# A change to a kernel

A Trainium2 kernel in Tile. Each change is traced through the code before it is run; then its result is given, and at the end why.

## The inputs

From the reference program:

~~~python
D_MODEL = 1024
BATCH = 1
SEQ = 512
DEPTH = 2
DEEPNORM_ALPHA = (2.0 * DEPTH) ** 0.25
DEEPNORM_BETA = (8.0 * DEPTH) ** -0.25
LN_EPS = 1e-5
N_ATTN_HEADS = 8
REL_BUCKETS = 32
REL_MAX_DIST = 2048
A_HEADS = 8
A_HEAD_DIM = D_MODEL // 16
A_WIDTH = A_HEADS * A_HEAD_DIM
A_PATTERNS = ((128, 1), (512, 4), (2048, 16))
A_BLOCK = 128
B_HEADS = 4
B_HEAD_DIM = D_MODEL // 8
B_WIDTH = B_HEADS * B_HEAD_DIM
B_CHUNK = 128
B_CONV = 4
AB_AQ = 0
AB_AK = AB_AQ + A_WIDTH
AB_AV = AB_AK + A_WIDTH
AB_BQ = AB_AV + A_WIDTH
AB_BK = AB_BQ + B_WIDTH
AB_BV = AB_BK + B_WIDTH
AB_BO = AB_BV + B_WIDTH
AB_BI = AB_BO + B_WIDTH
AB_BF = AB_BI + B_HEADS
AB_PROJ = AB_BF + B_HEADS
AB_MIX = A_WIDTH + B_WIDTH
C_HEADS = 8
C_GROUPS = 2
C_HPG = C_HEADS // C_GROUPS
C_HEAD_DIM = D_MODEL // 8
C_WIDTH = C_HEADS * C_HEAD_DIM
CMP_BLOCK = 32
CMP_STRIDE = 16
CMP_HIDDEN = 256
SLC_BLOCK = 64
SLC_TOP_N = 16
WIN = 512
C_QBLOCK = 64
C_OFF_KV = C_WIDTH
C_PROJ = C_OFF_GATE + 3 * C_HEADS
~~~

The reference program's inputs, by name, type and shape:

~~~text
x: float32 [1, 512, 1024]
rel_bias: float32 [32, 8]
ln_g: float32 [2, 2, 1024]
ln_b: float32 [2, 2, 1024]
ab_w_in: float32 [1, 1024, 3592]
ab_gate_b: float32 [1, 8]
ab_conv: float32 [1, 4, 1024]
ab_head_norm: float32 [1, 512]
ab_w_out: float32 [1, 1024, 1024]
c_w_in: float32 [1, 1024, 2584]
c_gate_b: float32 [1, 24]
c_cmp_pos: float32 [1, 2, 32, 128]
c_cmp_w1: float32 [1, 2, 4096, 256]
c_cmp_w2: float32 [1, 2, 256, 128]
c_w_out: float32 [1, 1024, 1024]
moe_wr_g: float32 [2, 1024, 4]
moe_br_g: float32 [2, 4]
moe_wr_e: float32 [2, 4, 1024, 4]
moe_br_e: float32 [2, 4, 4]
moe_w_gate: float32 [2, 16, 1024, 512]
moe_w_up: float32 [2, 16, 1024, 512]
moe_w_down: float32 [2, 16, 512, 1024]
~~~

## The kernel

This version passes the check below. Parts that the changes do not touch are left out, as marked.

~~~python
import math
from contextlib import ExitStack
import concourse.bass as bass
import concourse.tile as tile
from concourse import mybir
from concourse._compat import with_exitstack
F32 = mybir.dt.float32
F32R = mybir.dt.float32r
BF16 = mybir.dt.bfloat16
I32 = mybir.dt.int32
AF = mybir.ActivationFunctionType
OP = mybir.AluOpType
AX = mybir.AxisListType
ORDERED = (mybir.EngineType.PE, mybir.EngineType.Activation, mybir.EngineType.DVE)
PSUM = bass.MemoryType.PSUM
DRAM = bass.MemoryType.DRAM
S, D, P = 512, 1024, 128
NB = S // P
KT = D // P
E, H = 16, 512
# ... lines 21 to 23 left out
NY = 640
OOB = 2048.0
POFF = [0, 128, 384, 768]
RING, RA, SPLITS = 9, 4, 4
def view(ap, offset, dims):
    return bass.AP(tensor=ap.tensor, offset=ap.offset + offset, ap=dims)
def mid(ap, n):
    return ap[:, None, :].to_broadcast([ap.shape[0], n, ap.shape[1]])
def last(ap, n):
    return ap.unsqueeze(len(ap.shape)).to_broadcast(list(ap.shape) + [n])
class Stream:
    def __init__(self, k):
        self.k = k
# ... lines 37 to 59 stand in the diff
        r = self.raw[n][q]
        if engine is k.nc.vector:
            engine.tensor_copy(h, r)
        else:
            k.nc.scalar.copy(h, r)
        self.parts[n, q] = (h, None)
    def low(self, n, q, engine=None):
        h = self.parts[n, q][0]
        lo = self.k.split.tile([P, 1024], F32R, name="sl")
        self.parts[n, q] = (h, lo)
        r = self.raw[n][q]
        (engine or self.k.nc.vector).tensor_tensor(lo, r, h.bitcast(F32), op=OP.subtract)
    def split(self, n, q):
        if n < len(self.chunks) and (n, q) not in self.parts:
            self.high(n, q)
            self.low(n, q)
# ... lines 76 to 83 left out
def rsqrt(k, v, n, tag):
    nc = k.nc
    y = k.small.tile([P, n], F32, name=tag + "y", bufs=2)
# ... lines 87 to 91 left out
def ln_stats(k, x, st=None):
    nc = k.nc
    if st is None:
        st = k.small.tile([P, 2, 6], F32, name="lnst", bufs=2)
        for w in range(2):
            nc.vector.bn_stats(st[:, w], x[w])
    mv = k.small.tile([P, 2], F32, name="lnmv", bufs=2)
    nc.vector.bn_aggr(mv, st.rearrange("p a b -> p (a b)"))
    r = k.small.tile([P, 1], F32, name="lnr", bufs=2)
    nc.scalar.activation(r, mv[:, 1:2], AF.Sqrt, bias=k.eps)
    return mv, r
def ln_alone(k, x, t, gb, mv, r):
    nc = k.nc
    for w in range(2):
        c = slice(w * 512, w * 512 + 512)
        nc.vector.scalar_tensor_tensor(t[:, c], x[w], mv[:, 0:1], gb[:, 0, c], op0=OP.subtract, op1=OP.mult)
        if w == 0:
            nc.vector.reciprocal(r, r)
        nc.vector.scalar_tensor_tensor(t[:, c], t[:, c], r, gb[:, 1, c], op0=OP.mult, op1=OP.add)
def ln_scale(k, x, t, mv, r, shared=False):
# ... lines 112 to 115 left out
    b = k.small.tile([P, 1], F32, name="lnb", bufs=2)
# ... lines 117 to 119 left out
def ln_affine(k, t, gb, shared=False):
    nc = k.nc
    c = [slice(w * 512, w * 512 + 512) for w in range(2)]
# ... lines 123 to 127 left out
class InOrder:
    def __init__(self, k, engines=ORDERED):
        self.k = k
        self.before = {}
# ... lines 132 to 135 left out
    def __exit__(self, *exc):
# ... lines 137 to 139 left out
        def follow(i, name):
            k.tc.add_manual_dep(i, name, info, reason="issue order")
# ... lines 142 to 150 left out
def bank(k, name):
    return k.ps.tile([P, 512], F32, name=name, bufs={"acc": 2, "s": 2, "pt": 2, "x": 1, "o": 1}[name])
def sbank(k):
    k.turn = (k.turn + 1) % 3
    return bank(k, "x" if k.turn == 2 else "s")
def weights_blocks(k, n, xh, xl, evac):
    nc, st = k.nc, k.stream
    ps = {}
    def step(eb, part):
        if part == 0:
            ps[eb] = bank(k, "acc")
        for q in (2 * part, 2 * part + 1):
            h, lo = st.get(n, q)
            for j in range(2):
                kt = 2 * q + j
# ... lines 166 to 172 left out
def tokens_blocks(k, n, xh, xl, evac):
    nc, st = k.nc, k.stream
    def step(tb):
        ps = bank(k, "acc")
        c = slice(tb * P, tb * P + P)
        for q in range(4):
            h, lo = st.get(n, q)
            for j in range(2):
                kt = 2 * q + j
# ... lines 182 to 195 left out
        ps = bank(k, "acc")
# ... lines 197 to 206 left out
        ps = [bank(k, "acc") for _ in range(2)]
# ... lines 208 to 232 left out
def out_second(k, n, yh, yl, tt, which, moe):
    nc = k.nc
    gb = k.s["a"].tile([P, 2, D], F32, name="s")
    nc.gpsimd.dma_start(gb, view(k.gb, which * 2 * D, [[0, P], [D, 2], [1, D]]))
    rows = [tt[tb // 2][:, tb % 2] for tb in range(NB)]
# ... lines 238 to 246 left out
        for tb in range(NB + 1):
# ... lines 248 to 276 left out
    ps = bank(k, "acc")
    for kt in range(KT):
# ... lines 279 to 293 left out
def turned(k, Pt, kb):
    nc = k.nc
    n = 512 - P * kb
    pp = bank(k, "pt")
    for i in range(kb, NB):
        nc.tensor.transpose(pp[:, P * (i - kb):P * (i - kb) + P], Pt[:, POFF[i] + P * kb:POFF[i] + P * kb + P], k.ident)
    pt = k.w2.tile([P, 512], F32, name="w2k")
# ... lines 301 to 324 left out
    t = k.rawA.tile([P, 2, 4, S], F32R, name="raw")
# ... lines 326 to 349 left out
        pp = k.ps.tile([P, 4, P], F32, name="pt", bufs=2)
# ... lines 351 to 355 left out
def mixer_ab(k, a, moe, prefetch):
    nc, st = k.nc, k.stream
    small = k.small
    ch = k.ch_ab
    def slot(n, shape=(P, 4, S), dtype=F32):
        return k.s[n].tile(list(shape), dtype, name="s")
    for n in ch[0:2]:
        t = k.rawA.tile([P, 4096], F32, name="raw")
        st.raw[n] = [t[:, q * 1024:(q + 1) * 1024] for q in range(4)]
# ... lines 365 to 402 left out
    with InOrder(k):
        for q in range(4):
# ... lines 405 to 411 left out
            for lo_first in range(3):
                for j in range(2):
                    kt = 2 * q + j
# ... lines 415 to 450 left out
    pc = k.ps.tile([P, 2, NB, 4], F32, name="pt", bufs=2)
    for tb in range(NB):
# ... lines 453 to 484 left out
        for tb in range(NB):
# ... lines 486 to 508 left out
        for tb in range(NB):
# ... lines 510 to 515 left out
        pp = k.ps.tile([P, 4, P], F32, name="pt", bufs=2)
# ... lines 517 to 533 left out
    for tb in range(NB):
# ... lines 535 to 538 left out
    class Unit:
# ... lines 540 to 550 left out
        def turn(self, kb):
# ... lines 552 to 572 left out
def mixer_c(k, a, xs, pre, vv, moe, prefetch):
    nc, st = k.nc, k.stream
    small = k.small
    ch = k.ch_c
    XH = [xs[kt // 4][0][:, kt % 4] for kt in range(KT)]
    XL = [xs[kt // 4][1][:, kt % 4] for kt in range(KT)]
    def slot(n, shape=(P, 4, S), dtype=F32):
# ... lines 580 to 600 left out
    pg = k.ps.tile([P, NB, 24], F32, name="pt", bufs=2)
    for tb in range(NB):
# ... lines 603 to 623 left out
        ps = bank(k, "acc")
# ... lines 625 to 637 left out
        pf = k.ps.tile([P, 2, 64], F32, name="pt", bufs=2)
# ... lines 639 to 676 left out
    class Unit:
# ... lines 678 to 707 left out
        def turn(self, kb):
# ... lines 709 to 715 left out
            pt = k.w2.tile([P, 512], F32, name="w2k")
            nc.scalar.copy(pt[:31], pp[:31])
            return pt
        def times(self, kb, pt):
# ... lines 720 to 726 left out
            elif self.br == 0:
                nc.tensor.matmul(o, vc[:, self.g], pt[:31], start=False, stop=False)
        def end(self):
# ... lines 730 to 736 left out
            nc.scalar.copy(y[0][:, self.h % 4], o)
# ... lines 738 to 742 left out
    out_second(k, ch[10], [yx[0][:, j] for j in range(4)], [yx[1][:, j] for j in range(4)], tt, 2, moe)
class Moe:
    def __init__(self, k, a, layer):
        self.k, self.a, self.layer = k, a, layer
        nc = k.nc
        self.h = k.hmid[layer]
        self.acc = k.hacc[layer]
        self.last = 3 * E - 2 + layer
        self.wr = k.keep.tile([P, KT, 20], F32, name="wr")
        nc.gpsimd.dma_start(self.wr, a["wr"][layer])
        self.br = k.keep.tile([P, 20], F32, name="br")
        nc.gpsimd.dma_start(self.br, view(a["br"], layer * 20, [[0, P], [1, 20]]))
        self.lg = k.keep.tile([P, NB, 5, 4], F32, name="lg")
        self.pay = k.keep.tile([P, NB, 16, 4], F32R, name="rpay")
        for tb in range(NB):
            nc.gpsimd.tensor_copy(self.pay[:, tb, :, 0:2], k.tok[:, tb:tb + 1, None].to_broadcast([P, 16, 2]))
    def prepare(self):
        k, nc = self.k, self.k.nc
        gbt = k.small.tile([P, 2, KT], F32, name="gbt")
        nc.gpsimd.dma_start(gbt, self.a["gbt"][2 * self.layer])
        pb = bank(k, "o")
        for kt in range(KT):
            nc.tensor.matmul(pb[:, :20], gbt[:, 1, kt:kt + 1].to_broadcast([P, P]), self.wr[:, kt], start=kt == 0,
                             stop=kt == KT - 1)
        nc.vector.tensor_tensor(self.br, self.br, pb[:, :20], op=OP.add)
        nc.vector.tensor_tensor(self.wr, self.wr, last(gbt[:, 0], 20), op=OP.mult)
    def turn(self, tb, t):
        k = self.k
        if tb == 0:
            self.hT = k.s["b"].tile([P, 2, KT, P], F32, name="s")
        hT = self.hT[:, tb % 2]
        transposed(k, t, (hT[:, 0:4], hT[:, 4:8]))
    def logits(self, tb):
        k, nc = self.k, self.k.nc
        pl = bank(k, "ox"[tb % 2])
        for kt in range(KT):
            nc.tensor.matmul(pl[:, :20], self.hT[:, tb % 2, kt], self.wr[:, kt], start=kt == 0, stop=kt == KT - 1)
        nc.vector.tensor_tensor(self.lg[:, tb].rearrange("p a b -> p (a b)"), pl[:, :20], self.br, op=OP.add)
    def save(self, tb, t):
        self.k.nc.sync.dma_start(self.h[tb * P:(tb + 1) * P, :], t)
    def scaled(self, tb, t):
        k, nc = self.k, self.k.nc
        if tb % 2 == 0:
            self.ha = k.s["c"].tile([P, 2, D], F32, name="s")
        nc.scalar.activation(self.ha[:, tb % 2], t, AF.Copy, scale=ALPHA)
        nc.sync.dma_start(self.acc[tb * P:(tb + 1) * P, :], self.ha[:, tb % 2])
    def route(self):
        k, nc = self.k, self.k.nc
# ... lines 791 to 797 stand in the diff
            n = 4 - d
            below, above = (beats[:, :, i:i + 5 * (n - 1) + 1:5] for i in (4 * d, d))
            nc.vector.tensor_tensor(below, v[:, :, 0:n], v[:, :, d:4], op=OP.is_ge)
            nc.vector.tensor_tensor(above, v[:, :, d:4], v[:, :, 0:n], op=OP.is_gt)
        rank = sm.tile([P, NB, 5, 4], F32, name="rank")
        nc.vector.tensor_reduce(rank.rearrange("p t g e -> p (t g) e"),
                                beats.rearrange("p a (i j) -> p a i j", i=4), axis=AX.X, op=OP.add)
        ohg = sm.tile([P, NB, 4], F32, name="ohg")
        nc.vector.tensor_scalar(ohg, rank[:, :, 0], 0.5, None, op0=OP.is_lt)
# ... lines 807 to 809 left out
        pp = k.ps.tile([P, 8, 16], F32, name="pt", bufs=2)
        for tb in range(NB):
# ... lines 812 to 814 left out
        for tb in range(NB):
            nc.tensor.matmul(pp[:, 4], k.ones, A[:, tb], start=tb == 0, stop=tb == NB - 1)
        self.pos = k.keep.tile([P, NB, 16], F32, name="rpos")
        nc.vector.tensor_tensor(self.pos, pp[:, 0:4], A, op=OP.mult)
        self.cnt = k.keep.tile([P, 16], I32, name="rcnt")
        flags = k.keep.tile([P, 4], I32, name="rfl")
        ox = self.ox.rearrange("p a b -> p (a b)")
        over = ox[:, 124:188].rearrange("p (a e) -> p a e", a=4)
        def later():
            nc.vector.tensor_copy(self.cnt, pp[:, 4])
            for i, most in enumerate((P, P // 2, P // 4, 3 * P // 4)):
                nc.vector.scalar_tensor_tensor(over[:, i], pp[:, 4], float(most), k.pow2, op0=OP.is_gt, op1=OP.mult)
            nc.vector.tensor_reduce(ox[:, 0:4], over, axis=AX.X, op=OP.add)
            nc.vector.tensor_copy(flags, ox[:, 0:4])
# ... lines 829 to 835 stand in the diff
            self.bit = {}
            m = ox[:, 16:36].rearrange("p (t g) -> p t g", t=NB)
            nc.vector.tensor_reduce(m, self.lg, axis=AX.X, op=OP.max)
            ex = ox[:, 36:116].rearrange("p (t g e) -> p t g e", t=NB, g=5)
            nc.vector.tensor_tensor(ex, self.lg, last(m, 4), op=OP.subtract)
            return lambda: weights(ex)
        def weights(ex):
            nc.scalar.activation(ex, ex, AF.Exp)
            self.wt = k.keep.tile([P, NB, 16], F32, name="rwt")
            wg = self.wt.rearrange("p t (g e) -> p t g e", g=4)
            nc.vector.tensor_tensor(wg, ex[:, :, 1:5], Ag, op=OP.mult)
            w = ox[:, 116:124].rearrange("p (a t) -> p a t", a=2)
            nc.vector.tensor_reduce(w[:, 0], ex[:, :, 0], axis=AX.X, op=OP.add)
            nc.vector.tensor_reduce(w[:, 1], self.wt, axis=AX.X, op=OP.add)
            nc.vector.tensor_tensor(w[:, 0], w[:, 0], w[:, 1], op=OP.mult)
            nc.vector.reciprocal(w[:, 0], w[:, 0])
            nc.vector.tensor_tensor(self.wt, self.wt, last(w[:, 0], 16), op=OP.mult)
            hi, lo = self.pay[:, :, :, 2], self.pay[:, :, :, 3]
# ... lines 854 to 885 stand in the diff
                                            bounds_check=S - 1, oob_is_err=False)
    def scatter(self, y, idx):
        return self.k.nc.gpsimd.indirect_dma_start(
            out=self.acc, out_offset=bass.IndirectOffsetOnAxis(ap=idx, axis=0), in_=y, in_offset=None,
            bounds_check=S - 1, oob_is_err=False, compute_op=OP.add)
    def more_than(self, engine, i, e):
        if (engine, i, e) not in self.bit:
            self.bit[engine, i, e] = self.k.nc.snap((self.many[engine, i] >> e) & 1)
        return self.bit[engine, i, e] > 0
    def by_size(self, engine, e, f):
        most, half = (self.more_than(engine, i, e) for i in (1, 2))
        with self.k.tc.If(most) as c:
            f(1)
        with c.Else():
            with self.k.tc.If(half) as d:
                f(2)
            with d.Else():
                f(4)
    def by_count(self, e, move):
        most, half, whole = (self.more_than(mybir.EngineType.Pool, i, e) for i in (1, 2, 3))
        with self.k.tc.If(most) as c:
            with self.k.tc.If(whole) as d:
                move(slice(0, P))
            with d.Else():
                move(slice(0, 3 * P // 4))
        with c.Else():
            with self.k.tc.If(half) as d:
                move(slice(0, P // 2))
            with d.Else():
                move(slice(0, P // 4))
    def blocks(self, name):
        return bank(self.k, name).rearrange("p (a b) -> p a b", a=4)
    def turn_rows(self, x, name="pt"):
        px = [self.blocks(name) for _ in range(2)]
# ... lines 920 to 927 stand in the diff
                few()
    def keep_halves(self, e, x, px):
        nc = self.k.nc
        def high():
            for j in range(2):
                nc.scalar.copy(x[1][:, 4 * j:4 * j + 4], px[j])
        def low():
# ... lines 935 to 942 stand in the diff
        raw = {kt: chunk[kt // 2][:, kt % 2 * 512:kt % 2 * 512 + 512] for kt in blocks}
        def high():
            for kt in blocks:
                nc.scalar.copy(t[kt][:, 0], raw[kt])
# ... lines 947 to 954 stand in the diff
        self.k.nc.vector.tensor_copy(x[:, 4:8], px[1])
    def up(self, ps, x, chunk, n, blocks, t=None):
        m, wide = P // n, 512 // n
        if t and n == 1:
            for kt in blocks:
                mm3(self.k.nc, ps, x[1][:, kt], x[2][:, kt], t[kt][:, 0], t[kt][:, 1], kt == 0, kt == KT - 1)
            return
        if t:
            x = x[0]
        for kt in blocks:
            for i in range(n):
# ... lines 966 to 971 stand in the diff
    def hidden(self, s, ps, weight, n):
        r, c = slice(0, P if n == 1 else P // 2), slice(0, 512 // max(n, 2))
        u = ps[:, 256:512] if n == 1 else ps[P // 2:, c]
        self.k.nc.vector.scalar_tensor_tensor(s[r, c], s[r, c], weight[r], u, op0=OP.mult, op1=OP.mult)
    def turn_hidden(self, pp, s, n):
        r = P if n == 1 else P // 2
        for b in range(2):
# ... lines 979 to 989 stand in the diff
    def results(self, y, py, n, half):
        nc = self.k.nc
        m = P // n
        for i in range(half * max(n, 2) // 2, (half + 1) * max(n, 2) // 2):
            wide = 1024 // max(n, 2)
            x = py[i] if n == 1 else py[0][i * m:(i + 1) * m, 0:wide]
            c = y[0:m, i * wide:(i + 1) * wide]
            if half:
                nc.vector.tensor_copy(c, x)
            else:
                nc.scalar.copy(c, x)
    def table(self):
        k, nc = self.k, self.k.nc
        self.less = k.moe.tile([P, P], BF16, name="less", bufs=1)
        nc.gpsimd.memset(self.less, 0.0)
        nc.gpsimd.memset(self.less[:, 32:64], -32.0)
    def fetch_beyond(self, e):
        pool = mybir.EngineType.Pool
        idx = self.got[e, 1][0]
        over = self.more_than(pool, 0, e)
        with self.k.tc.If(over):
            c = self.k.nc.values_load(self.cnt[0:1, e:e + 1], engines=(pool,), min_val=0, max_val=S)
            self.by_rest(c, lambda n: self.fetch(self.go[0:P // n], idx[0:P // n]))
    def by_rest(self, c, f):
        with self.k.tc.If(c > P + P // 2) as i:
            f(1)
        with i.Else():
            with self.k.tc.If(c > P + P // 4) as i:
# ... lines 1018 to 1068 stand in the diff
        elif m % RING >= RA and self.last + m % RING - RA < 3 * E:
            self.load(self.last + m % RING - RA)
    def run(self, following, finish):
        k, nc, st = self.k, self.k.nc, self.k.stream
        ch = k.ch_moe[self.layer]
# ... lines 1074 to 1108 stand in the diff
            weights()
# ... lines 1110 to 1126 stand in the diff
        s = [k.moe.tile([P, 256], F32, name="hs", bufs=2) for _ in range(2)]
        h = k.moe.tile([P, 4, P], F32, name="hm", bufs=1)
        pp = {}
        def gate(f):
            self.by_size(act, e, lambda n: self.gate(s[f], ps[f], n))
            self.by_size(dve, e, lambda n: self.hidden(s[f], ps[f], weight, n))
        def split(f, j):
            m = e + f // 2
            if m < E:
                ch = st.raw[k.ch_moe[self.layer][3 * m + f % 2]]
                self.parts[m, f % 2, j] = self.halve(m, ch, range(4 * j, 4 * j + 4))
        def up(f, j):
            return lambda n: self.up(ps[f], x, w[f], n, range(4 * j, 4 * j + 4), self.parts[e, f, j])
        def lows(*parts):
# ... lines 1141 to 1151 stand in the diff
                    hot(0)
                find(n)
                if n < 3:
                    hot(n + 1)
                if n == 0:
                    self.fetch_beyond(0)
                if n == 2:
                    fetch(2)
        if e == 0:
            split(0, 0)
        self.by_size(pe, e, up(0, 0))
        split(0, 1)
# ... lines 1164 to 1170 stand in the diff
        gate(0)
        self.by_size(pe, e, up(1, 0))
        split(1, 1)
        first(1)
        pp = self.blocks("x")
        self.by_size(pe, e, lambda n: (self.turn_hidden(pp, s[0], n), up(1, 1)(n)))
# ... lines 1177 to 1195 stand in the diff
        if final:
            lows(2, 4)
        if not final:
            turn(e + 1)
        split(2, 0)
        self.by_size(pe, e, lambda n: self.down(py, h, w[2], n, range(2, 4)))
        self.reload(3 * e + 2)
        if not final:
            keep(e + 1)
        self.by_size(act, e, lambda n: self.results(y, py, n, 0))
        self.by_size(dve, e, lambda n: self.results(y, py, n, 1))
        if e + 3 < E:
# ... lines 1208 to 1213 stand in the diff
        if e == E - 2:
            self.accs = k.rawA.tile([P, NB, D], F32, name="raw")
            for f in following:
                st.load(f, k.rawA)
            self.t = k.rawA.tile([P, 4096], F32R, name="raw")
            pp = bank(k, "pt")
            for tb in range(NB):
                nc.tensor.transpose(pp[:, tb * P:tb * P + P], oh[E - 1][:, tb].bitcast(F32), k.ident)
            nc.scalar.copy(self.t[:, 2048:2560], pp)
            for f in following:
                for q in range(4):
                    st.high(f, q)
    def tail(self, t, y, acc, gb, emit):
        k, nc = self.k, self.k.nc
        e = E - 1
        for w in range(2):
            c, cl = slice(w * 512, w * 512 + 512), slice(1024 + w * 512, 1536 + w * 512)
            nc.scalar.copy(t[:, c], y[:, c])
            nc.vector.tensor_tensor(t[:, cl], y[:, c], t[:, c].bitcast(F32), op=OP.subtract)
        ps, stats, rows = {}, {}, {}
        alone = 0 if self.layer == 0 else NB - 1
        banks = (("s", "s"), ("x", "o")) + ((("s", "s"), ("x", "o")), (("acc", "acc"), ("pt", "pt")))[self.layer]
        by_pe = ((), (1, 2, 3))[self.layer]
        def back(tb):
            ps[tb] = [bank(k, n) for n in banks[tb]]
            for w in range(2):
                if tb in by_pe:
                    nc.tensor.matmul(ps[tb][w], k.ident, acc[:, tb, w * 512:w * 512 + 512], start=True, stop=False)
# ... lines 1242 to 1247 left out
            self.by_size(ORDERED[0], e, lambda n: rows_back(slice(0, P // n)))
        def add(tb):
            rows[tb] = ps[tb] if tb in by_pe else halves(acc[:, tb])
            if tb not in by_pe:
                for w in range(2):
                    nc.vector.tensor_tensor(rows[tb][w], rows[tb][w], ps[tb][w], op=OP.add)
        def scale(tb):
            if tb != alone:
                ln_scale(k, rows[tb], acc[:, tb], *stats[tb])
        def affine(tb):
            if tb == alone:
                ln_alone(k, rows[tb], acc[:, tb], gb, *stats[tb])
            else:
                ln_affine(k, acc[:, tb], gb)
        def stats_(tb):
            stats[tb] = ln_stats(k, rows[tb])
        first, rest, products, end = emit
        soon = self.layer == 0
        back(0)
        back(1)
        add(0)
# ... lines 1269 to 1271 left out
        if soon:
            affine(0)
            first(0, acc[:, 0])
        add(1)
        for tb in range(1, NB + 2):
# ... lines 1277 to 1299 left out
def trunk(ctx, tc, a, out, upto=4):
# ... lines 1301 to 1303 left out
    k.turn = 0
    k.gb = a["gb"]
    k.stream = st = Stream(k)
    moe_aps = [[a["moe"][l, e, j] for e in range(E) for j in range(3)] for l in range(2)]
    k.ch_ab = st.add([a["xT"]] + [a["abw"][j] for j in range(7)] + [a["abo"][j] for j in range(2)])
    k.ch_moe = [st.add(moe_aps[0])]
# ... lines 1310 to 1313 left out
    dram = ctx.enter_context(tc.tile_pool(name="dram", bufs=1, space=DRAM))
# ... lines 1315 to 1318 left out
    k.rows = [dram.tile([2, P, NY], F32, name=f"rows{h}") for h in range(8)]
    const = ctx.enter_context(tc.tile_pool(name="const", bufs=1))
    k.keep = ctx.enter_context(tc.tile_pool(name="keep", bufs=1))
    k.split = ctx.enter_context(tc.tile_pool(name="split", bufs=SPLITS))
    k.rawA = ctx.enter_context(tc.tile_pool(name="rawA", bufs=RA))
    k.ps = ctx.enter_context(tc.tile_pool(name="ps", bufs=1, space=PSUM))
    def pool(stack, name, bufs=1, side="left"):
        return stack.enter_context(tc.tile_pool(name=name, bufs=bufs, side=side, reuse_waits="tile"))
    def mixer_pools(tag):
        left, right = ExitStack(), ExitStack()
        k.small = pool(left, "small" + tag)
        k.s = {n: pool(left, "slot" + n + tag) for n in "abcde"}
# ... lines 1331 to 1334 left out
    def moe_raw(tag):
        k.right = ExitStack()
        k.moer = pool(k.right, "moer" + tag, RING - RA - 2, "right")
    def moe_pools(tag):
        k.left = ExitStack()
        k.small = pool(k.left, "smallm" + tag)
        k.moe = pool(k.left, "moe" + tag)
        k.spare = pool(k.left, "spare" + tag)
        k.early = pool(k.left, "early" + tag)
    def prefetch(m, tag):
        def go(stage):
            if stage == 1:
                for j in range(3):
                    m.load(j)
            else:
                moe_raw(tag)
                for j in range(3, RING - 2):
                    m.load(j)
        return go
# ... lines 1354 to 1357 left out
    jp = k.w2.tile([P, P], I32, name="w2k")
    nc.gpsimd.iota(jp, pattern=[[1, P]], base=0, channel_multiplier=-1)
    k.ident = const.tile([P, P], F32, name="ident")
    nc.vector.tensor_scalar(k.ident, jp, 0.0, None, op0=OP.is_equal)
    k.before = const.tile([P, P], BF16, name="before")
    nc.vector.tensor_scalar(k.before, jp, 0.0, None, op0=OP.is_ge)
# ... lines 1364 to 1367 left out
    k.pow2 = const.tile([P, E], F32, name="pow2")
    for e in range(E):
        nc.gpsimd.memset(k.pow2[:, e:e + 1], 2.0 ** e)
    k.tok = const.tile([P, NB], F32, name="tok")
    nc.gpsimd.iota(k.tok, pattern=[[P, NB]], base=-2048, channel_multiplier=1, allow_small_or_imprecise_dtypes=True)
    k.iota = const.tile([P, P], BF16, name="iota")
    nc.gpsimd.iota(k.iota, pattern=[[1, P]], base=1, channel_multiplier=0, allow_small_or_imprecise_dtypes=True)
# ... lines 1375 to 1383 left out
    def second_gb(layer, slot):
        t = slot.tile([P, 2, D], F32, name="s")
        nc.gpsimd.dma_start(t, view(k.gb, (2 * layer + 1) * 2 * D, [[0, P], [D, 2], [1, D]]))
        return t
    def write(tb, t):
        for w in range(2):
            c = slice(w * 512, w * 512 + 512)
            nc.sync.dma_start(out[tb * P:(tb + 1) * P, c], t[:, c])
    to_out = (write,) + (lambda tb: None,) * 3
    x = {}
# ... lines 1394 to 1400 stand in the diff
        pp, ps = {}, {}
        def first(tb, t):
            nc.gpsimd.dma_start(k.h1[tb * P:(tb + 1) * P, :], t)
            c = slice(tb * P, (tb + 1) * P)
            for g in range(2):
                pp[g] = k.ps.tile([P, 4, P], F32, name="pt", bufs=2)
                for j in range(4):
                    nc.tensor.transpose(pp[g][:, j], t[:, (4 * g + j) * P:(4 * g + j + 1) * P], k.ident)
                nc.scalar.copy(x["s"][g][0][:, :, c], pp[g])
        def rest(tb):
            c = slice(tb * P, (tb + 1) * P)
            for h, lo in x["s"]:
                g = 0 if h is x["s"][0][0] else 1
                nc.vector.tensor_tensor(lo[:, :, c], pp[g], h[:, :, c].bitcast(F32), op=OP.subtract)
        def products(tb):
            n = k.ch_c[0]
            c = slice(tb * P, (tb + 1) * P)
            ps[tb] = bank(k, "acc")
            for lo_part in range(2):
                for q in range(4):
                    h, lo = st.get(n, q)
                    for kt in (2 * q, 2 * q + 1):
                        e = slice(kt % 2 * 512, kt % 2 * 512 + 512)
                        if lo_part:
                            nc.tensor.matmul(ps[tb], XL[kt][:, c], h[:, e], start=False, stop=kt == KT - 1)
                        else:
                            nc.tensor.matmul(ps[tb], XH[kt][:, c], h[:, e], start=kt == 0, stop=False)
                            nc.tensor.matmul(ps[tb], XH[kt][:, c], lo[:, e], start=False, stop=False)
                    if lo_part and tb == NB - 1:
                        st.split(n + 1, q)
            if tb == 1:
                st.load(k.ch_c[1], k.rawA)
        return gb, (first, rest, products, lambda tb: nc.scalar.copy(vv[:, tb], ps[tb]))
    moe_pools("0")
    if upto < 3:
# ... lines 1436 to 1442 stand in the diff
    for j in (2, 3):
        st.load(k.ch_c[j], k.rawA)
    m1 = Moe(k, a, 1)
    mixer_c(k, a, x["s"], [], x["vv"], m1, prefetch(m1, "1"))
    k.left.close()
    if upto < 4:
        k.right.close()
        nc.sync.dma_start(out, k.hmid[1])
        return
    def to_end():
# ... lines 1453 to 1455 left out
        gb = second_gb(1, pool(left, "gbe"))
        return gb, to_out
# ... lines 1458 to 1474 left out
def _layout(i):
# ... lines 1476 to 1478 left out
    def rows(w):
        return w.reshape(-1, P, w.shape[-1]).transpose(1, 0, 2)
    w = rows(f["ab_w_in"][0])
    cols = [1536, 2048, 2560, 3072, 0, 512, 1024]
    a = {
        "xT": c(rows(f["x"][0].T).reshape(P, 4096)),
# ... lines 1485 to 1487 left out
        "abo": c(np.stack([rows(f["ab_w_out"][0][j:j + 512]).reshape(P, 4096) for j in (512, 0)])),
# ... lines 1489 to 1492 left out
        "gb": c(np.stack([f["ln_g"].reshape(4, D), f["ln_b"].reshape(4, D)], 1)),
    }
    w = rows(f["c_w_in"][0])
# ... lines 1496 to 1499 left out
    a["cwo"] = c(np.stack([rows(f["c_w_out"][0][j:j + 512]).reshape(P, 4096) for j in (0, 512)]))
# ... lines 1501 to 1504 left out
    wr = np.concatenate([f["moe_wr_g"], f["moe_wr_e"].transpose(0, 2, 1, 3).reshape(2, D, 16)], -1)
    a["wr"] = c(wr.reshape(2, KT, P, 20).transpose(0, 2, 1, 3))
# ... lines 1507 to 1530 left out
~~~

## The check

Each version is built for the chip and then run in the instruction-level simulator with its race detector on. The run must end, and the outputs must be finite and agree with the reference within bounds. A version can fail by a data race, a semaphore race, a deadlock, NaN or inf, wrong values, a read of memory that it has not written, or a refusal by the build. The simulator fills memory that was never written with NaN and refuses most reads of bytes that still belong to an earlier tile. Tile gives a tile its slot at its first write; tiles of one tag take their slots in the order in which the code first writes them, while other ready work may be reordered; a deadlock over slots is found when the kernel is built.

## Change 1, to the kernel above

~~~diff
--- before.py
+++ after.py
@@ -37,23 +37,28 @@
         self.chunks = []
         self.raw = {}
         self.parts = {}
+        self.loaded = {}
     def add(self, aps):
         n = len(self.chunks)
         self.chunks += list(aps)
         return list(range(n, len(self.chunks)))
-    def load(self, n, pool, queue=None, tag="raw"):
+    def load(self, n, pool, queue=None, tag="raw", after=None):
         if n >= len(self.chunks) or n in self.raw:
             return
         queue = queue or self.k.nc.sync
         if tag == "raw":
             t = pool.tile([P, 4096], F32, name="raw")
             self.raw[n] = [t[:, q * 1024:(q + 1) * 1024] for q in range(4)]
-            for i in range(2):
-                queue.dma_start(t[:, i * 2048:(i + 1) * 2048], self.chunks[n][:, i * 2048:(i + 1) * 2048])
+            loads = [queue.dma_start(t[:, i * 2048:(i + 1) * 2048], self.chunks[n][:, i * 2048:(i + 1) * 2048])
+                     for i in range(2)]
         else:
             self.raw[n] = [pool.tile([P, 1024], F32, name=tag) for _ in range(4)]
-            for q, t in enumerate(self.raw[n]):
-                queue.dma_start(t, self.chunks[n][:, q * 1024:(q + 1) * 1024])
+            loads = [queue.dma_start(t, self.chunks[n][:, q * 1024:(q + 1) * 1024])
+                     for q, t in enumerate(self.raw[n])]
+        self.loaded[n] = loads[-1].ins
+        if after in self.loaded:
+            self.k.tc.add_manual_dep(loads[0].ins, self.loaded[after].name, mybir.DependencyInfo(
+                mybir.DependencyClass.Sync, mybir.DependencyReason.DATA), reason="few loads at a time")
     def high(self, n, q, engine=None):
         k = self.k
         h = k.split.tile([P, 1024], F32R, name="sh")
@@ -791,7 +796,7 @@
         sm = k.small
         beats = sm.tile([P, NB * 5, 16], BF16, name="beats")
         nc.vector.memset(beats, 0.0)
-        for t in self.gx:
+        for t in self.rows[0:2]:
             nc.gpsimd.memset(t, 0.0)
         v = self.lg.rearrange("p t g e -> p (t g) e")
         for d in range(1, 4):
@@ -829,7 +834,7 @@
             self.flags = nc.values_load(flags[0:1, 0:1], min_val=0, max_val=2 ** E - 1)
             pool = mybir.EngineType.Pool
             self.many = {(x, i): nc.values_load(flags[0:1, i:i + 1], engines=(x,), min_val=0, max_val=2 ** E - 1)
-                         for x in ORDERED + (pool,) for i in ((0, 1, 2, 3) if x is pool else (1, 2))}
+                         for x in ORDERED + (pool,) for i in ((0, 1, 2, 3) if x is pool else (0, 1, 2))}
             self.few = k.moe.tile([P, 2, E], F32, name="few", bufs=1)
             for i in range(2):
                 nc.vector.tensor_scalar(self.few[:, i], pp[:, 4], P * i + P / 4.0, None, op0=OP.is_le)
@@ -854,32 +859,28 @@
             nc.vector.tensor_copy(hi, self.wt)
             nc.vector.tensor_tensor(lo, self.wt, hi.bitcast(F32), op=OP.subtract)
         return later
-    def one_hot(self, e, j, repeat):
+    def one_hot(self, e, j, oh, repeat=None):
         k, nc = self.k, self.k.nc
-        oh = (k.split if j > 1 else k.early).tile([P, NB, P], F32R, name=("oh", "oho", "sl", "sl")[j],
-                                                  bufs=None if j > 1 else 1)
         pos = last(self.pos[:, :, e], P)
-        if repeat:
-            iota = k.early.tile([P, P], BF16, name="sloto" if j else "slot", bufs=1)
+        iota = k.iota
+        if repeat is not None:
+            iota = repeat
             nc.vector.scalar_tensor_tensor(iota, self.less, self.few[:, j, e:e + 1], k.iota, op0=OP.mult, op1=OP.add)
-        else:
-            iota = k.iota
         if j == 0:
             nc.vector.tensor_tensor(oh, mid(iota, NB), pos, op=OP.is_equal)
         else:
             nc.vector.scalar_tensor_tensor(oh, pos, float(-j * P), mid(iota, NB), op0=OP.add, op1=OP.is_equal)
-        return oh
-    def collect(self, e, oh, pp, c, to=0):
+    def collect(self, e, oh, pp):
+        pay = self.pay if oh.dtype == F32R else self.pay.bitcast(F32)
         for tb in range(NB):
-            self.k.nc.tensor.matmul(pp[:, c.start + to:c.stop + to], oh[:, tb], self.pay[:, tb, e, c], start=tb == 0,
-                                    stop=tb == NB - 1)
-    def slots(self, pp, tag="", weights=True, to=0):
-        k, nc = self.k, self.k.nc
-        wt, idx = (k.moe.tile([P, 1], t, name=n + tag, bufs=5) for n, t in (("wsl", F32), ("idx", I32)))
-        nc.vector.tensor_scalar(idx, pp[:, to:to + 1], OOB, None, op0=OP.add)
-        if weights:
-            nc.vector.tensor_reduce(wt, pp[:, to + 2:to + 4], axis=AX.X, op=OP.add)
-        return idx, wt
+            self.k.nc.tensor.matmul(pp, oh[:, tb], pay[:, tb, e, 0:pp.shape[1]], start=tb == 0, stop=tb == NB - 1)
+    def place(self, tag=""):
+        return [self.k.moe.tile([P, 1], t, name=n + tag, bufs=1 if tag else 8) for n, t in (("idx", I32), ("wsl", F32))]
+    def slots(self, got, pp):
+        nc = self.k.nc
+        nc.vector.tensor_scalar(got[0], pp[:, 0:1], OOB, None, op0=OP.add)
+        if pp.shape[1] > 2:
+            nc.vector.tensor_reduce(got[1], pp[:, 2:4], axis=AX.X, op=OP.add)
     def fetch(self, x, idx):
         self.k.nc.gpsimd.indirect_dma_start(out=x, out_offset=None, in_=self.h,
                                             in_offset=bass.IndirectOffsetOnAxis(ap=idx, axis=0),
@@ -920,8 +921,8 @@
         for kt in range(KT):
             self.k.nc.tensor.transpose(px[kt // 4][:, kt % 4], x[:, kt * P:(kt + 1) * P], self.k.ident)
         return px
-    def only_many(self, engine, e, many, few=None):
-        with self.k.tc.If(self.more_than(engine, 1, e)) as c:
+    def if_more(self, engine, i, e, many, few=None):
+        with self.k.tc.If(self.more_than(engine, i, e)) as c:
             many()
         if few:
             with c.Else():
@@ -935,8 +936,8 @@
             for j in range(2):
                 c = slice(4 * j, 4 * j + 4)
                 nc.vector.tensor_tensor(x[2][:, c], px[j], x[1][:, c].bitcast(F32), op=OP.subtract)
-        self.only_many(ORDERED[1], e, high, lambda: nc.scalar.copy(x[0][:, 0:4], px[0]))
-        self.only_many(ORDERED[2], e, low, lambda: nc.vector.tensor_copy(x[0][:, 4:8], px[1]))
+        self.if_more(ORDERED[1], 1, e, high, lambda: nc.scalar.copy(x[0][:, 0:4], px[0]))
+        self.if_more(ORDERED[2], 1, e, low, lambda: nc.vector.tensor_copy(x[0][:, 4:8], px[1]))
     def halve(self, e, chunk, blocks):
         k, nc = self.k, self.k.nc
         t = {kt: k.split.tile([P, 2, 512], F32R, name="sl") for kt in blocks}
@@ -947,8 +948,8 @@
         def low():
             for kt in blocks:
                 nc.vector.tensor_tensor(t[kt][:, 1], raw[kt], t[kt][:, 0].bitcast(F32), op=OP.subtract)
-        self.only_many(ORDERED[1], e, high)
-        self.only_many(ORDERED[2], e, low)
+        self.if_more(ORDERED[1], 1, e, high)
+        self.if_more(ORDERED[2], 1, e, low)
         return t
     def keep_rows(self, x, px):
         self.k.nc.scalar.copy(x[:, 0:4], px[0])
@@ -966,6 +967,12 @@
                 c = kt % 2 * 512 + i * wide
                 self.k.nc.tensor.matmul(ps[i * m:i * m + m, 0:wide], x[:, kt, 0:m], chunk[kt // 2][:, c:c + wide],
                                         start=kt == 0, stop=kt == KT - 1)
+    def up_at_once(self, ps, x, w, blocks):
+        for kt in blocks:
+            for i in range(4):
+                c = kt % 2 * 512 + i // 2 * 256
+                self.k.nc.tensor.matmul(ps[i * 32:i * 32 + 32, 0:256], x[:, kt, 0:32], w[i % 2][kt // 2][:, c:c + 256],
+                                        start=kt == 0, stop=kt == KT - 1)
     def gate(self, s, ps, n):
         r, c = slice(0, P if n == 1 else P // 2), slice(0, 512 // max(n, 2))
         self.k.nc.scalar.activation(s[r, c], ps[r, c], AF.Silu)
@@ -979,11 +986,12 @@
             for i in range(P // r):
                 c = b * P if n < 4 else 0
                 self.k.nc.tensor.transpose(pp[:, b, i * r:i * r + r], s[0:r, c:c + P], self.k.ident[0:r, 0:r])
-    def down(self, py, h, chunk, n, blocks):
+    def down(self, py, h, chunk, n, blocks, apart=1):
         m = P // n
         wide = 1024 // max(n, 2)
         for q in blocks:
-            x = h[:, q, 0:m] if n < 4 else h[:, q, q % 2 * m:q % 2 * m + m]
+            b = q // apart % 2
+            x = h[:, q, 0:m] if n < 4 else h[:, q if apart == 1 else q % 2, b * m:b * m + m]
             for i in range(1024 // wide):
                 out = py[i] if n == 1 else py[0][i * m:(i + 1) * m, 0:wide]
                 self.k.nc.tensor.matmul(out, x, chunk[q][:, i * wide:(i + 1) * wide], start=q == 0, stop=q == 3)
@@ -1018,51 +1026,69 @@
                 f(2)
             with i.Else():
                 f(4)
-    def overflow(self, e, j, n):
+    def beyond_up(self, e, j, n):
+        k = self.k
+        w = [k.stream.raw[c] for c in k.ch_moe[self.layer][3 * e:3 * e + 2]]
+        weight = self.got[e, j][1]
+        x = self.go.rearrange("p (a b) -> p a b", a=KT)
+        self.keep_rows(x, self.turn_rows(self.go))
+        ps = [bank(k, "acc" if e else "s") for _ in range(2 if n < 4 else 1)]
+        if n < 4:
+            for f in range(2):
+                self.up(ps[f], x, w[f], n, range(KT))
+        else:
+            self.up_at_once(ps[0], x, w, range(KT))
+        for f, p in enumerate(ps):
+            s = self.go[:, f * 256:f * 256 + 256]
+            self.gate(s, p, min(n, 2))
+            self.hidden(s, p, weight, min(n, 2))
+    def beyond_down(self, e, j, n, name="acc"):
         k, nc = self.k, self.k.nc
-        ch = k.ch_moe[self.layer][3 * e:3 * e + 3]
-        w = [k.stream.raw[c] for c in ch]
-        idx, weight = self.got[e, j]
-        self.keep_rows(self.ox, self.turn_rows(self.go))
         h = self.go[:, 512:1024].rearrange("p (a b) -> p a b", a=4)
-        ps = [bank(k, "acc" if e else "s") for _ in range(2)]
-        for f in range(2):
-            self.up(ps[f], self.ox, w[f], n, range(KT))
-        for f in range(2):
-            s = self.go[:, f * 256:f * 256 + 256]
-            self.gate(s, ps[f], n)
-            self.hidden(s, ps[f], weight, n)
-            pp = self.blocks("pt")
-            self.turn_hidden(pp, s, n)
-            nc.scalar.copy(h[:, 2 * f:2 * f + 2], pp[:, 0:2])
-        py = [bank(k, "acc" if e else "s") for _ in range(2)]
-        self.down(py, h, w[2], n, range(4))
+        pp = self.blocks("pt")
+        for f in range(2 if n < 4 else 1):
+            self.turn_hidden(pp[:, 2 * f:2 * f + 2], self.go[:, f * 256:f * 256 + 256], min(n, 2))
+        nc.scalar.copy(h[:, 0:2], pp[:, 0:2])
+        if n < 4:
+            nc.vector.tensor_copy(h[:, 2:4], pp[:, 2:4])
+        py = [bank(k, name) for _ in range(2 if n == 1 else 1)]
+        self.down(py, h, k.stream.raw[k.ch_moe[self.layer][3 * e + 2]], n, range(4), 2)
         for half in range(2):
             self.results(self.go, py, n, half)
-        self.scatter(self.go[0:P // n], idx[0:P // n])
-    def more(self, e):
+        self.scatter(self.go[0:P // n], self.got[e, j][0][0:P // n])
+    def many_beyond(self, e):
+        for j in range(1, 4):
+            if j > 1:
+                pp = bank(self.k, "pt")[:, 0:4]
+                oh = self.go[:, 0:NB * P].rearrange("p (a b) -> p a b", a=NB)
+                self.one_hot(e, j, oh)
+                self.collect(e, oh, pp)
+                self.got[e, j] = self.place("p")
+                self.slots(self.got[e, j], pp)
+                self.fetch(self.go, self.got[e, j][0])
+            self.beyond_up(e, j, 1)
+            self.beyond_down(e, j, 1, "acc" if e else "s")
+    def more(self, e, down, q):
         k, nc = self.k, self.k.nc
-        self.ox = k.split.tile([P, KT, P], F32, name="sl")
-        v = nc.snap((self.flags >> e) & 1)
-        with k.tc.If(v > 0):
+        with k.tc.If(nc.snap((self.flags >> e) & 1) > 0) as some:
             c = nc.values_load(self.cnt[0:1, e:e + 1], min_val=0, max_val=S)
-            self.by_rest(c, lambda n: self.overflow(e, 1, n))
-            def rest(j):
-                with k.tc.If(c > j * P):
-                    pp = bank(k, "pt")
-                    self.collect(e, self.one_hot(e, j, False), pp, slice(0, 4))
-                    self.got[e, j] = self.slots(pp, "p")
-                    self.fetch(self.go, self.got[e, j][0])
-                    self.overflow(e, j, 1)
-                    if j < 3:
-                        rest(j + 1)
-            rest(2)
+            if down:
+                with k.tc.If(c < 2 * P + 1):
+                    self.by_rest(c, lambda n: self.beyond_down(e, 1, n))
+            else:
+                with k.tc.If(c > 2 * P) as i:
+                    self.many_beyond(e)
+                with i.Else():
+                    self.by_rest(c, lambda n: self.beyond_up(e, 1, n))
+        with some.Else():
+            nc.tensor.matmul(q[:1,0:1], k.ident[:,0:1], k.ident[:,0:1], start=True, stop=True)
     def load(self, m, queue=None):
         k = self.k
         r = m % RING if m < self.last else RA
         pool, tag = ((k.rawA, "raw") if r < RA else (k.moer, "raw") if r < RING - 2 else
                      (k.spare, "raw") if r == RING - 2 else (k.split, "sh"))
-        k.stream.load(k.ch_moe[self.layer][m], pool, queue, tag)
+        ch = k.ch_moe[self.layer]
+        k.stream.load(ch[m], pool, queue, tag, ch[m - 2] if m >= RING else None)
     def reload(self, m):
         if m + RING < self.last:
             self.load(m + RING)
@@ -1074,35 +1100,46 @@
         pe, act, dve, pool = ORDERED + (mybir.EngineType.Pool,)
         self.go = k.moe.tile([P, D], F32, name="go", bufs=1)
         self.ox = k.moe.tile([P, 2, P], F32, name="hs", bufs=2)
-        self.gx = [k.early.tile([P, D], F32, name=f"gx{i}", bufs=1) for i in range(2)]
+        self.rows = [k.moe.tile([P, D], F32, name=f"rows{i}", bufs=1) for i in range(4)]
         got, oh, x, px = {}, {}, {}, {}
         self.parts = {}
         self.got = got
         def turn(e):
-            px[e] = self.turn_rows(self.gx[e % 2])
+            px[e] = self.turn_rows(self.rows[e % 4])
         def keep(e):
             x[e] = [k.early.tile([P, KT, P], F32R if i else F32, name=f"mx{i}", bufs=1) for i in range(3)]
             self.keep_halves(e, x[e], px[e])
+        def hot(e):
+            oh[e] = k.early.tile([P, NB, P], F32R, name="oh", bufs=1)
+            beyond = k.early.tile([P, NB, P], F32R, name="oho", bufs=1)
+            iota = [k.early.tile([P, P], BF16, name="slot" + "o" * j, bufs=1) for j in range(2)]
+            self.one_hot(e, 0, oh[e], iota[0])
+            self.if_more(dve, 0, e, lambda: self.one_hot(e, 1, beyond, iota[1]))
+            self.oho = beyond
         def find(e):
             pp = bank(k, "o")
-            self.collect(e, oh[e], pp, slice(0, 4))
-            self.collect(e, self.oho, pp, slice(0, 4), 4)
-            got[e] = self.slots(pp)
-            got[e, 1] = self.slots(pp, "o", to=4)
+            self.collect(e, oh[e], pp[:, 0:4])
+            self.if_more(pe, 0, e, lambda: self.collect(e, self.oho, pp[:, 4:8]))
+            got[e], got[e, 1] = self.place(), self.place("o")
+            self.slots(got[e], pp[:, 0:4])
+            self.if_more(dve, 0, e, lambda: self.slots(got[e, 1], pp[:, 4:8]))
         def fetch(e):
-            self.by_count(e, lambda r: self.fetch(self.gx[e % 2][r], got[e][0][r]))
+            self.by_count(e, lambda r: self.fetch(self.rows[e % 4][r], got[e][0][r]))
         self.table()
         with k.order:
             later = self.route()
             for e in range(2):
-                oh[e] = self.one_hot(e, 0, False)
+                oh[e] = k.early.tile([P, NB, P], F32R, name="oh", bufs=1)
+                self.one_hot(e, 0, oh[e])
                 pp = bank(k, "ox"[e])
-                self.collect(e, oh[e], pp, slice(0, 2))
-                got[e] = self.slots(pp, weights=False)
-                self.fetch(self.gx[e], got[e][0])
+                self.collect(e, oh[e], pp[:, 0:2])
+                got[e] = self.place()
+                self.slots(got[e], pp[:, 0:2])
+                self.fetch(self.rows[e], got[e][0])
             for m in range(RING - 2, RING):
                 self.load(m, nc.gpsimd)
-            nc.gpsimd.memset(self.go, 0.0)
+            for t in self.rows[2:4] + [self.go]:
+                nc.gpsimd.memset(t, 0.0)
             weights = later()
             turn(0)
             keep(0)
@@ -1110,17 +1147,17 @@
         self.order = InOrder(k, ORDERED + (pool,))
         with self.order:
             for e in range(E):
-                self.expert(e, x[e], turn, keep, find, fetch, oh, following)
-        y = self.y
+                self.expert(e, x[e], turn, keep, hot, find, fetch, oh, following)
+        y = self.rows[E % 4]
         gb, emit = finish()
         with self.order:
             self.tail(self.t, y, self.accs, gb, emit)
-    def expert(self, e, x, turn, keep, find, fetch, oh, following):
+    def expert(self, e, x, turn, keep, hot, find, fetch, oh, following):
         k, nc, st = self.k, self.k.nc, self.k.stream
         pe, act, dve, pool = ORDERED + (mybir.EngineType.Pool,)
         final = e == E - 1
         w = [st.raw[c] for c in k.ch_moe[self.layer][3 * e:3 * e + 3]]
-        y = self.y = k.moe.tile([P, D], F32, name="y", bufs=2)
+        y = self.rows[(e + 1) % 4]
         if final:
             nc.gpsimd.memset(y, 0.0)
         ps = [bank(k, "acc") for _ in range(2)]
@@ -1141,11 +1178,6 @@
             for f in following:
                 for q in range(*parts):
                     st.low(f, q)
-        def hot(n):
-            oh[n] = self.one_hot(n, 0, True)
-            self.oho = self.one_hot(n, 1, True)
-        if 0 < e < E - 3:
-            hot(e + 3)
         def first(n):
             if e == 0:
                 if n == 0:
@@ -1164,7 +1196,7 @@
         self.by_size(pe, e, up(0, 1))
         first(0)
         if e == 0:
-            self.more(0)
+            self.more(0, False, bank(k,'o'))
             self.reload(0)
         split(1, 0)
         idx, weight = self.got[e]
@@ -1177,19 +1209,20 @@
         nc.scalar.copy(h[:, 0:2], pp[:, 0:2])
         gate(1)
         if e:
-            self.more(e)
+            self.more(e, False, bank(k,'o'))
             self.reload(3 * e)
-        if final:
-            for tb in range(NB):
-                nc.sync.dma_start(self.accs[:, tb], self.acc[tb * P:(tb + 1) * P, :])
-        else:
-            self.fetch_beyond(e + 1)
         self.reload(3 * e + 1)
         if final:
             lows(0, 2)
         py = [bank(k, "s") for _ in range(2)]
         self.by_size(pe, e, lambda n: self.down(py, h, w[2], n, range(2)))
         first(2)
+        self.more(e, True, bank(k,'o'))
+        if final:
+            for tb in range(NB):
+                nc.sync.dma_start(self.accs[:, tb], self.acc[tb * P:(tb + 1) * P, :])
+        else:
+            self.fetch_beyond(e + 1)
         pq = self.blocks("x")
         self.by_size(pe, e, lambda n: self.turn_hidden(pq, s[1], n))
         nc.vector.tensor_copy(h[:, 2:4], pq[:, 0:2])
@@ -1208,6 +1241,8 @@
             first(3)
             if e:
                 find(e + 3)
+            if e + 4 < E:
+                hot(e + 4)
             fetch(e + 3)
         if not final:
             self.by_count(e, lambda r: self.scatter(y[r], idx[r]))
@@ -1394,7 +1429,7 @@
     def to_mixer_c():
         close()
         mixer_pools("1")
-        gb = second_gb(0, k.s["c"])
+        gb = second_gb(0, k.s["d"])
         x["s"] = [tuple(k.xa.tile([P, 4, S], F32R, name=n) for n in "hl"), raw_halves(k)]
         XH, XL = ([x["s"][kt // 4][i][:, kt % 4] for kt in range(KT)] for i in range(2))
         vv = x["vv"] = k.s["b"].tile([P, NB, 512], F32, name="s")
@@ -1436,7 +1471,7 @@
         def fin():
             close()
             mixer_pools("1")
-            return second_gb(0, k.s["c"]), to_out
+            return second_gb(0, k.s["d"]), to_out
         m0.run(k.ch_c[:1], fin)
         return
     m0.run(k.ch_c[:1], to_mixer_c)
~~~

### Trace

1. Hunks in order.
 - `Stream.load` keeps the last DMA per chunk in `loaded` and can add a Sync edge between loads (`after`).
 - `route` zeroes `self.rows[0:2]` in place of `gx`, and `many` gains index 0 on PE, Activation and DVE.
 - `one_hot` and `slots` now take their output tiles, and `collect` its output slice. `place` makes the `idx`/`wsl` tiles with `bufs=1 if tag else 8`; it was 5 for every tag.
 - `only_many` becomes `if_more`, with a flag index.
 - `up_at_once` and `down(..., apart)` are added.
 - `overflow` splits into `beyond_up`, `beyond_down` and `many_beyond`. `more` runs twice per expert, with a dummy matmul into an `"o"` bank in the Else.
 - `load` passes `ch[m - 2]`.
 - `run` makes four `rows` tiles, plus `hot` and `find` with conditional second halves. `y` becomes `rows[(e + 1) % 4]`.
 - `expert` moves the fetches, and `hot(e + 4)` follows `find(e + 3)`.
 - `second_gb` moves to slot "d".

2. Row ring. Does `y` overwrite rows still needed? Expert 0 reads `rows[0]` and writes y in `rows[1]`; `turn(1)` reads `rows[1]` before `results(y, ...)`. Expert 0 fetches expert 3 into `rows[3]`. Expert 7 writes y in `rows[0]`, after `turn(8)`. Expert 15 writes `rows[0]`, and `y = self.rows[E % 4]` is `rows[0]`. First bytes come from the memset of `rows[0:2]` in `route` and of `self.rows[2:4] + [self.go]` in `run`. Stale rows past the count are finite and meet a zero weight. This closes.

3. `up_at_once`. Are gate and up in the halves that `gate` and `hidden` read? With i = 0..3, `w[i % 2]` and column `i // 2 * 256` give partitions 0-31 gate of f0, 32-63 gate of f1, 64-95 up of f0, 96-127 up of f1. `gate(s, p, min(n, 2))` reads partitions 0-63, and `u = ps[P // 2:, c]` reads 64-127. The four groups share a bank but lie in four quadrants; the Trainium skill's PSUM page makes zero regions per bank and quadrant on trn2, so their interleaved starts do not clear each other. The weights of 32-63 repeat those of 0-31 through `less[:, 32:64] = -32`. In `down` with `apart=2`, q = 0..3 reads h block q % 2 at columns (q // 2) * 32: q=0 is f0 columns 0-127 at slot block 0, q=1 the next 128, q=2 and q=3 those of f1 at block 1. This agrees.

4. One-hot order. `oh` and `oho` have `bufs=1`. At e=0, `first(n)` does `find(n)` then `hot(n + 1)` for n < 3; `first(3)` does `find(3)`; then `hot(4)`. At e=1, `find(4)` then `hot(5)`. The last pair is `hot(15)` at e=11 and `find(15)` at e=12. Each `oh[n]` is read before `oh[n + 1]` is written, and `oh[15]` survives to the transposes at e = 14. One slot is enough here.

5. `place("o")`. How long does `got[e, 1]` live, against `bufs=1`? Tile names are `"idxo"` and `"wslo"`, one slot each. The first write is in `find(e)`: `self.if_more(dve, 0, e, lambda: self.slots(got[e, 1], pp[:, 4:8]))`. The readers are `fetch_beyond(e)` (`idx = self.got[e, 1][0]`), `beyond_up` (`weight = self.got[e, j][1]`) and `beyond_down` (`self.scatter(self.go[0:P // n], self.got[e, j][0][0:P // n])`).

6. First trips at e=0, in code order.
 - `first(0)`: `find(0)` writes `idxo` of expert 0 into the only slot; `fetch_beyond(0)` reads it.
 - `self.more(0, False, ...)`: `beyond_up(0, 1, n)` reads `wslo`; `many_beyond(0)` also scatters with `idxo` here.
 - `first(1)`: `find(1)` makes `got[1, 1] = self.place("o")`, whose `idxo` write needs the slot.
 - `first(2)`: `find(2)` wants the slot again.
 - Only then `self.more(0, True, bank(k,'o'))`, whose `beyond_down(0, 1, n)` scatters with expert 0's `idxo`.
 So the slot is wanted by `find(1)` before its last reader in code order has been reached.

7. Can the scheduler issue that reader ahead of the `find(1)` write? The body runs under `self.order = InOrder(k, ORDERED + (pool,))`, which keeps issue order on PE, Activation, DVE and Pool. `find(1)`'s write is a DVE instruction. `beyond_down(0)` contains DVE work (`self.results(self.go, py, n, half)` with half=1) that produces the `go` the scatter reads, and that DVE work lies behind `find(1)`'s write. Write of expert 1's `idxo` -> release of expert 0's -> scatter of expert 0 -> DVE `results` -> DVE order -> write of expert 1's `idxo`. This is a cycle.

8. Could the runtime condition save it? Dependencies and slots are settled at build, with both branches in the code; an `If` whose flag is zero still holds the accessors. Nor is it special to e=0: at expert 1, `find(4)` needs the slot while experts 2 and 3 still have `got` entries to read. Three to four live tiles are needed from `idxo` and one exists. The parent's `bufs=5` covered this.

9. `place("")`, bufs=8. Live at once are experts e to e+3, plus the two early ones, whose `wsl` is never written. Enough. `place("p")`, one slot: j=2 is written, fetched and scattered before j=3 in the same sequence. Enough.

10. Dummy matmul. `q[:1,0:1]` is written from `k.ident[:,0:1]` twice: one fp32 output from SBUF operands, legal. No reader exists; bank "o" is freed by the `slots` reads of `find` that precede it. It adds no wait on a later instruction.

11. Load chain. `ch[m - 2] if m >= RING` points to an earlier load, so the edge goes backward in code order. No cycle shows in the printed lines. Space: two `gx` and two `y` of 4 KiB per partition become four `rows` of 4 KiB, so that total does not grow.

12. Weighing. Row reuse, the packed quadrants, the one-hot order and the dummy matmul close. The single slot of `idxo` does not: the write in `find(1)` waits on a scatter that is behind it in DVE order, on every schedule and for any data. The forecast is a slot deadlock found when the kernel is built, before any value is computed.

Verdict before the run: it deadlocks (chance of passing: 4 in 100).

### Result

The version deadlocked.

~~~text
DeadlockException: Deadlock detected!
Tile rpay_18788 (needed by I-18789, InstTensorCopy from kernel.py::763) is waiting for a slot of tag 'rpay' (without tag= or offset=, a tile's tag is its name) of pool 'keep' (bufs=1); all of that tag's slots are held by rpay_160.
Tile raw_4546 (needed by I-4548, InstDMACopy from kernel.py::52) is waiting for a slot of tag 'raw' (without tag= or offset=, a tile's tag is its name) of pool 'moer0' (bufs=3); all of that tag's slots are held by raw_2156, raw_2159, raw_2162.
Tile raw_5549 (needed by I-5551, InstDMACopy from kernel.py::52) is waiting for a slot of tag 'raw' (without tag= or offset=, a tile's tag is its name) of pool 'spare0' (bufs=1); all of that tag's slots are held by raw_2535.
Tile raw_3486 (needed by I-3488, InstDMACopy from kernel.py::52) is waiting for a slot of tag 'raw' (without tag= or offset=, a tile's tag is its name) of pool 'rawA' (bufs=4); all of that tag's slots are held by raw_1788, raw_1791, raw_2153, raw_3299.
Tile idxo_3404 (needed by I-3408, BassTileConditionalBlock from kernel.py::925) is waiting for a slot of tag 'idxo' (without tag= or offset=, a tile's tag is its name) of pool 'moe0' (bufs=1); all of that tag's slots are held by idxo_2890.
If the tiles on a line above must be live at the same time, raise bufs= for their tag or give some of them another tag.
  line 1562, in kernel: with _tile.TileContext(nc, schedule_with_timeline_sim=True) as tc:
~~~

## Trying a fix

Steps 5 to 8 found it: `idxo_3404` waits on tag 'idxo' of 'moe0' (bufs=1), held by `idxo_2890`, and I-3408 is the block at line 925, inside `if_more`. The rpay, moer0, spare0 and rawA lines are likely work queued behind it. `place` must size "o" apart from "p".

~~~diff
--- before.py
+++ after.py
@@ -876,5 +876,6 @@
             self.k.nc.tensor.matmul(pp, oh[:, tb], pay[:, tb, e, 0:pp.shape[1]], start=tb == 0, stop=tb == NB - 1)
     def place(self, tag=""):
-        return [self.k.moe.tile([P, 1], t, name=n + tag, bufs=1 if tag else 8) for n, t in (("idx", I32), ("wsl", F32))]
+        bufs = {"": 8, "o": 4, "p": 1}[tag]
+        return [self.k.moe.tile([P, 1], t, name=n + tag, bufs=bufs) for n, t in (("idx", I32), ("wsl", F32))]
     def slots(self, got, pp):
         nc = self.k.nc
~~~

Experts 0, 1 and 2 have live `idxo` tiles when `more(0, True, ...)` scatters; `find(3)` comes after it, so three slots suffice and four leave one spare. Later experts repeat that distance. The three tags then hold 26 small tiles, against 30 before the change, so space is a slight risk. A fault in the new conditional blocks, the load chain or the moved slot "d" could still have been hidden. Chance of passing: 82 in 100.

The patched version passed the check.

The pass confirms that four slots for `idxo` and `wslo` end the deadlock; the patched version was not run on a chip. The patch cures the fault and adds no order. It keeps both halves of `more` and gives up only part of the slot saving: 26 small tiles in place of 20. By the forecast's count three slots would do, but no run tried that. That the rpay and raw waits were downstream was a guess, borne out here.

## Why change 1 failed

The rule comes from the message and from Tile's slot and release rules: a slot is free again only after every accessor of its tile, those in conditional blocks included. Before the change `slots` gave every tag `bufs=5`, and this protected every expert. For expert 0 alone the order helped too: `overflow` did its scatter inside the single `self.more(0)`, ahead of `first(1)`, so no later `find` came between its tile and its last reader. For expert 1 `find(2)` and `find(3)` already came before `self.more(1)`, so one slot would not have been enough in the old order either.

On a chip. The build stops while the instructions are being ordered, so no program exists and nothing reaches a chip.

The trace in hindsight. The trace reached the right cause. Steps 5 to 7 decided it: one slot, and at e=0 `find(1)` and `find(2)` ahead of the last reader of what `find(0)` wrote. Step 7's DVE order rests on an `InOrder` body that is left out; the results bear it out.

Step 8 is false in "Three to four live tiles": expert e's last reader is in `more(e, True, ...)`, before `find(e + 3)`, so at most three are needed.

Step 10 is false in "It adds no wait on a later instruction": "o" has bufs 1, so the next `find` bank must wait for the dummy's tile. It is also false that `find` always frees the bank for it: from expert 1 on, the bank of `more(e, True, ...)` follows that of `more(e, False, ...)`, with no `find` between them. These waits close no cycle, as the build of the patched version shows.

The first result left values and races not run; the patched version passed on both.

To carry over. When a change gives a tag fewer slots or moves a tile's last reader later, count one tile and those first written between its write and its last reader in code order, conditional readers included, and compare with `bufs`. If the count is larger, it is a deadlock where the last reader, or work that it needs, is ordered behind a write that waits for the slot.
